# Hybrid layer: FFN, windowed attention with gated recurrence, second FFN

A Trainium2 kernel in Tile, and a series of changes to it. Each change is traced through the code, then its result is given.

The kernel runs one layer on 512 tokens of width 1024: a gated FFN, a mixer that gates windowed attention and a linear recurrence, and a second FFN, each post-normalized and added to the residual `h`. TensorE multiplies operands that are mostly split into a high and a low `F32R` part, and accumulates in eight PSUM banks under the tag `ps`. Weights, activations and temporaries rotate through `NSLOT` = 42 SBUF slots under the tag `slot`; `dma_to` issues the weight DMAs ahead of use. Every normalization goes through `rstd_of`, which turns a sum of squares into a reciprocal root with ScalarE's `Sqrt`, VectorE's reciprocal and one Newton step, in small tiles tagged by width. `later` and `point` place deferred work in program order, and the framework derives the waits from the tracked reads and writes of each tile.

## The inputs

The reference program's inputs, by name, type and shape:

~~~text
x: float32 [1, 512, 1024]
ffn1_pre_g: float32 [1, 1024]
ffn1_w1: float32 [1, 1024, 2816]
ffn1_w3: float32 [1, 1024, 2816]
ffn1_w2: float32 [1, 2816, 1024]
ffn1_post_g: float32 [1, 1024]
mix_pre_g: float32 [1, 1024]
w_in: float32 [1, 1024, 3584]
conv_w: float32 [1, 4, 1024]
conv_b: float32 [1, 1024]
rg_a_w: float32 [1, 16, 64, 64]
rg_a_b: float32 [1, 1024]
rg_x_w: float32 [1, 16, 64, 64]
rg_x_b: float32 [1, 1024]
lru_lambda: float32 [1, 1024]
w_lru_out: float32 [1, 1024, 1024]
attn_sinks: float32 [1, 16]
rel_bias: float32 [32, 16]
w_attn_out: float32 [1, 1024, 1024]
w_gate: float32 [1, 1024, 2048]
b_gate: float32 [1, 2048]
w_o: float32 [1, 1024, 1024]
mix_post_g: float32 [1, 1024]
ffn2_pre_g: float32 [1, 1024]
ffn2_w1: float32 [1, 1024, 2816]
ffn2_w3: float32 [1, 1024, 2816]
ffn2_w2: float32 [1, 2816, 1024]
ffn2_post_g: float32 [1, 1024]
~~~

## The kernel

This version passes the check below.

~~~python
from contextlib import ExitStack
import numpy as np
import concourse.bass as bass
import concourse.tile as tile
from concourse import mybir
from concourse._compat import with_exitstack
from concourse.masks import make_identity
F32 = mybir.dt.float32
F32R = mybir.dt.float32r
AF = mybir.ActivationFunctionType
ALU = mybir.AluOpType
P = 128
SEQ = 512
D = 1024
KT = D // P
D_FF = 2816
FT = D_FF // P
NT = SEQ // P
N_HEADS = 16
N_KV = 4
HD = 64
N_BUCKETS = 32
EPS = 1e-6
NEG = -1e30
NREL = 383
V_CW, V_CB, V_BA, V_BX, V_LAM, V_BG, V_G1, V_SINK, V_N = 0, 32, 40, 48, 56, 64, 80, 88, 104
def _onehot():
    oh = np.zeros((N_BUCKETS, NREL + 1), np.float32)
    for c in range(NREL):
        rel = c - 255
        n = abs(rel)
        if n < 8:
            b = n
        else:
            b = 8
            while b < 15 and n * n >= 64 << (b - 7):
                b += 1
        oh[b + (16 if rel > 0 else 0), c] = 1.0
    return oh
@with_exitstack
def hybrid_layer(ctx: ExitStack, tc: tile.TileContext, a: dict, out: bass.AP):
    nc = tc.nc
    act, dve, pool, pe, sp = nc.scalar, nc.vector, nc.gpsimd, nc.tensor, nc.sync
    cp = ctx.enter_context(tc.tile_pool(name="cp", bufs=1))
    sm = ctx.enter_context(tc.tile_pool(name="sm", bufs=4))
    sb = ctx.enter_context(tc.tile_pool(name="sb", bufs=NSLOT))
    pp = ctx.enter_context(tc.tile_pool(name="pp", bufs=8, space=bass.MemoryType.PSUM))
    uid = [0]
    def slot(shape, dt=F32, name="s"):
        uid[0] += 1
        return sb.tile(shape, dt, tag="slot", name=f"{name}_{uid[0]}")
    def bank(name="ps"):
        uid[0] += 1
        return pp.tile([P, 512], F32, tag="ps", name=f"{name}_{uid[0]}")
    def small(w, name="m", bufs=4):
        uid[0] += 1
        return sm.tile([P, w], F32, tag=f"sm{w}", name=f"{name}_{uid[0]}", bufs={1: 11, 4: 12}.get(w, bufs))
    def f32(ap):
        return ap.bitcast(F32)
    ident = cp.tile([P, P], F32, name="ident")
    vec = cp.tile([P, V_N], F32, name="vec")
    chalf = cp.tile([P, KT], F32, name="chalf")
    cneg = cp.tile([P, KT], F32, name="cneg")
    bhalf = cp.tile([P, 4 * KT + 8], F32, name="bhalf")
    cp.tile([P, 192], F32, name="gap")
    sm.tile([P, 256], F32, name="gap2", bufs=1)
    uT = cp.tile([P, 2, KT, SEQ], F32R, name="uT")
    h = {}
    h_scr = tc.dram_tile([NT, P, D], F32, name="h_scr")
    def h_load(src):
        for t in range(NT):
            h[t] = slot([P, D], name="h")
            sp.dma_start(out=h[t], in_=src[t])
    order = []
    def want(name, n):
        order.extend((name, i) for i in range(n))
    paired = set()
    def want_ffn(na, nb, n):
        for i in range(n):
            order.extend([(na, i), (nb, i)])
        for i in range(n, FT, 2):
            paired.update(range(len(order), len(order) + 4))
            order.extend([(na, i), (na, i + 1), (nb, i), (nb, i + 1)])
    want_ffn("w1a", "w3a", NC1)
    want("w2a", FT)
    order += [("xr", i) for i in range(8)]
    order += [("wg", i) for i in range(8)]
    order += [("wk", 0), ("wk", 1), ("wv", 0), ("wv", 1)]
    order += [("wq", 0), ("wq", 1)]
    order += [("xg", i) for i in range(8)]
    att_units = [("lru", 0), ("wq", 2), ("wq", 3), ("lru", 1), ("wq", 4), ("wq", 5), ("lru", 2), ("lru", 3)]
    att_units += [("wq", 6), ("lru", 4), ("wq", 7), ("lru", 5), ("lru", 6), ("lru", 7)]
    att_units += [("wg", i) for i in range(8, 16)]
    order += att_units
    order += [("wao", i) for i in range(8)]
    want("wo", 8)
    want_ffn("w1b", "w3b", NC2)
    want("w2b", FT)
    st = {"dma": 0, "split": 0, "get": 0}
    raws, pairs = {}, {}
    def dma_to(n):
        while st["dma"] < min(n, len(order)):
            nm, i = order[st["dma"]]
            r = slot([P, D], name=f"raw_{nm}{i}")
            sp.dma_start(out=r, in_=a[nm][i * P : (i + 1) * P, :])
            raws[st["dma"]] = r
            st["dma"] += 1
    def split_to(n):
        while st["split"] < min(n, len(order)) and st["split"] not in paired:
            k = st["split"]
            dma_to(k + 1)
            r = raws.pop(k)
            hi = slot([P, D], F32R, name="whi")
            lo = slot([P, D], F32R, name="wlo")
            act.activation(hi, r, AF.Copy)
            dve.tensor_tensor(out=lo, in0=r, in1=f32(hi), op=ALU.subtract)
            pairs[k] = (hi, lo)
            st["split"] += 1
    def get(nm, i, ahead=2, rawahead=3):
        k = st["get"]
        assert order[k] == (nm, i), (order[k], nm, i)
        dma_to(k + 1 + ahead)
        split_to(k + 1 + ahead)
        dma_to(st["split"] + rawahead)
        st["get"] += 1
        return pairs.pop(k)
    due = []
    now = [0]
    def later(n, fn, rank=1):
        uid[0] += 1
        due.append((now[0] + n, rank, uid[0], fn))
    def point(flush=False):
        now[0] += 1
        while True:
            first = min((d[0] for d in due), default=None)
            if first is None or (first > now[0] and not flush):
                return
            item = min(d for d in due if d[0] == first) if flush else min((d for d in due if d[0] <= now[0]), key=lambda d: d[1:])
            due.remove(item)
            item[3]()
    def split2(hi, lo, src):
        act.activation(hi, src, AF.Copy)
        dve.tensor_tensor(out=lo, in0=src, in1=f32(hi), op=ALU.subtract)
    def mm_feat(ps, w, c0=0, c1=SEQ, xh=None, xl=None):
        wh, wl = w
        for k in range(KT):
            s = slice(k * P, (k + 1) * P)
            h_ = uT[:, 0, k, c0:c1] if xh is None else xh[k][:, c0:c1]
            l_ = uT[:, 1, k, c0:c1] if xl is None else xl[k][:, c0:c1]
            pe.matmul(ps[:, c0:c1], wh[:, s], h_, start=k == 0, stop=False)
            pe.matmul(ps[:, c0:c1], wl[:, s], h_, start=False, stop=False)
            pe.matmul(ps[:, c0:c1], wh[:, s], l_, start=False, stop=k == KT - 1)
            if c1 - c0 == SEQ and k % 4 == 3:
                point()
    def unit(nm, i, **kw):
        w = get(nm, i)
        ps = bank("f")
        mm_feat(ps, w, **kw)
        return ps
    def mm_tok(acc, x, t, w, first, last, ns=(0, 1)):
        wh, wl = w
        c = slice(t * P, (t + 1) * P)
        for n in ns:
            s = slice(n * 512, (n + 1) * 512)
            pe.matmul(acc[n], x[:, 0, c], wh[:, s], start=first, stop=False)
            pe.matmul(acc[n], x[:, 0, c], wl[:, s], start=False, stop=False)
            pe.matmul(acc[n], x[:, 1, c], wh[:, s], start=False, stop=last)
    def rstd_of(ssq, scale=1.0, during=lambda: None):
        n = ssq.shape[-1]
        w = 1 if n == 2 else n
        v, q, r, e, r2 = (small(w, x) for x in ("v", "q", "r", "e", "r2"))
        if n == 2:
            dve.tensor_scalar(out=v, in0=ssq[:, 0:1], scalar1=ssq[:, 1:2], scalar2=D * EPS, op0=ALU.add, op1=ALU.add)
        else:
            dve.tensor_scalar(out=v, in0=ssq, scalar1=D * EPS, scalar2=None, op0=ALU.add)
        act.activation(q, v, AF.Sqrt)
        during()
        dve.reciprocal(r, q)
        if w == 1:
            dve.scalar_tensor_tensor(out=e, in0=r, scalar=v, in1=r, op0=ALU.mult, op1=ALU.mult)
        else:
            dve.tensor_tensor(out=e, in0=r, in1=r, op=ALU.mult)
            dve.tensor_tensor(out=e, in0=e, in1=v, op=ALU.mult)
        s = scale * D**0.5
        dve.tensor_scalar(out=e, in0=e, scalar1=-0.5 * s, scalar2=1.5 * s, op0=ALU.mult, op1=ALU.add)
        dve.tensor_tensor(out=r2, in0=r, in1=e, op=ALU.mult)
        return r2
    def bcast(name):
        t = slot([P, D], name=f"bc_{name}")
        src = a[name]
        pool.dma_start(out=t, in_=bass.AP(tensor=src.tensor, offset=src.offset, ap=[[0, P], [1, D]]))
        return t
    def post_norm(acc, t, gpost, scale, dst, after=None):
        ss = small(2, "ss")
        fg = slot([P, D], name="fg")
        junk = slot([P, D], name="junk")
        cs = [slice(n * 512, (n + 1) * 512) for n in range(2)]
        for n, c in enumerate(cs):
            act.activation(junk[:, c], acc[n], AF.Square, accum_out=ss[:, n : n + 1])
        dve.tensor_tensor(out=fg[:, cs[0]], in0=acc[0], in1=gpost[:, cs[0]], op=ALU.mult)
        r = rstd_of(ss, scale, lambda: dve.tensor_tensor(out=fg[:, cs[1]], in0=acc[1], in1=gpost[:, cs[1]], op=ALU.mult))
        for n in range(2):
            c = slice(n * 512, (n + 1) * 512)
            dve.scalar_tensor_tensor(out=dst[:, c], in0=fg[:, c], scalar=r, in1=h[t][:, c], op0=ALU.mult, op1=ALU.add)
            if after:
                after(n, c)
    def norms(acc, t, gpost, scale, gpre, spill):
        hg = slot([P, D], name="hg")
        junk = slot([P, D], name="junk")
        ss = small(2, "ss")
        def half(n, c):
            act.activation(junk[:, c], h[t][:, c], AF.Square, accum_out=ss[:, n : n + 1])
            dve.tensor_tensor(out=hg[:, c], in0=h[t][:, c], in1=gpre[:, c], op=ALU.mult)
        post_norm(acc, t, gpost, scale, h[t], half)
        if spill:
            sp.dma_start(out=h_scr[t], in_=h.pop(t))
        r = rstd_of(ss)
        dve.tensor_scalar(out=hg[:, :512], in0=hg[:, :512], scalar1=r, scalar2=None, op0=ALU.mult)
        act.activation(hg[:, 512:], hg[:, 512:], AF.Copy, scale=r)
        return hg
    def transpose_mm(hg):
        banks = []
        for half in range(2):
            ps = bank("tr")
            for k in range(4):
                kk = half * 4 + k
                pe.transpose(ps[:, k * P : (k + 1) * P], hg[:, kk * P : (kk + 1) * P], ident)
            banks.append(ps)
        return banks
    def transpose_out(banks, t, xf=None):
        c = slice(t * P, (t + 1) * P)
        for half, ps in enumerate(banks):
            ks = slice(half * 4, half * 4 + 4)
            v = ps.rearrange("p (k c) -> p k c", k=4)
            act.activation(uT[:, 0, ks, c], v, AF.Copy)
            dve.tensor_tensor(out=uT[:, 1, ks, c], in0=v, in1=f32(uT[:, 0, ks, c]), op=ALU.subtract)
        if xf:
            transpose_xf(banks, t, xf)
    def transpose_xf(banks, t, xf):
        for half, ps in enumerate(banks):
            v = ps.rearrange("p (k c) -> p k c", k=4)
            act.activation(xf[half, t // 2][:, :, (t % 2) * P : (t % 2 + 1) * P], v, AF.Copy)
    def tok_gemm(nm, xs, n, R, gpost_name, scale, gpre_name, first, x_to=None, xf=None, spill=False):
        F = n - R
        acc = {}
        w = {}
        def accs(t):
            if t not in acc:
                acc[t] = [bank("acc"), bank("acc")]
            return acc[t]
        pre = min(2, F)
        x_to = x_to or (lambda k: None)
        for k in range(pre):
            x_to(k + 1)
            w[k] = get(nm, k, ahead=pre - k + 1)
        if pre:
            for tt in ((0, 1), (2, 3)):
                for k in range(pre):
                    for t in tt:
                        mm_tok(accs(t), xs[k], t, w[k], k == 0, False)
                        if t % 2:
                            point()
        for k in range(pre, F):
            x_to(k + 2)
            w[k] = get(nm, k, ahead=2 + (R - 2) * (k + 1) // F)
            for t in range(NT):
                mm_tok(accs(t), xs[k], t, w[k], k == 0, False)
                if t % 2:
                    point()
        point(True)
        for k in range(F, n):
            x_to(k + 1)
            w[k] = get(nm, k, ahead=max(0, n - 1 - k), rawahead=2)
        gpost = bcast(gpost_name)
        gpre = bcast(gpre_name) if gpre_name else None
        us, trs = {}, {}
        split_to(st["get"] + len(first))
        dma_to(st["split"] + 2)
        for t in range(NT):
            for ns in ((0,), (1,)):
                for k in range(F, n):
                    mm_tok(accs(t), xs[k], t, w[k], k == 0, k == n - 1, ns)
            if not gpre_name:
                o = slot([P, D], name="o")
                def store(nn, c, t=t, o=o):
                    sp.dma_start(out=out[t * P : (t + 1) * P, c], in_=o[:, c])
                post_norm(acc[t], t, gpost, scale, o, store)
                continue
            if t == NT - 1:
                break
            if t >= 1:
                trs[t - 1] = transpose_mm(us[t - 1])
            if t == NT - 2:
                transpose_out(trs[t - 1], t - 1)
            us[t] = norms(acc[t], t, gpost, scale, gpre, spill)
            if t == NT - 2 and xf:
                transpose_xf(trs[t - 1], t - 1, xf)
            elif t == 1:
                transpose_out(trs[t - 1], t - 1, xf)
        if not gpre_name:
            return
        t = NT - 1
        ws, bs = [], []
        for i, key in enumerate(first):
            ws.append(get(*key, ahead=len(first) - 1 - i, rawahead=2))
            bs.append(bank("f"))
            mm_feat(bs[i], ws[i], 0, 256)
            if i == 0:
                tr = transpose_mm(us[t - 1])
                us[t] = norms(acc[t], t, gpost, scale, gpre, spill)
                transpose_out(tr, t - 1, xf)
        transpose_out(transpose_mm(us[t]), t, xf)
        get_ahead()
        for w_, b in zip(ws, bs):
            mm_feat(b, w_, 256, 512)
        return bs
    def get_ahead():
        split_to(st["get"] + 2)
        dma_to(st["split"] + 3)
    def silu_mul(ps1, ps3, R=None):
        t = slot([P, 2, SEQ], name="sw")
        if R is None:
            act.activation(t[:, 0, :], ps1, AF.Silu)
            dve.tensor_tensor(out=t[:, 1, :], in0=ps3, in1=t[:, 0, :], op=ALU.mult)
        else:
            dve.tensor_tensor(out=t[:, 0, :], in0=ps1, in1=R, op=ALU.mult)
            dve.tensor_tensor(out=t[:, 1, :], in0=ps3, in1=R, op=ALU.mult)
            act.activation(t[:, 0, :], t[:, 0, :], AF.Silu)
            dve.tensor_tensor(out=t[:, 1, :], in0=t[:, 1, :], in1=t[:, 0, :], op=ALU.mult)
        return t[:, 1, :]
    class Hidden:
        def __init__(self):
            self.f, self.t, self.done = [], {}, 0
        def to(self, n):
            while self.done < min(n, len(self.f)):
                hT = slot([P, 2, SEQ], F32R, name="hT")
                split2(hT[:, 0, :], hT[:, 1, :], self.f[self.done])
                self.f[self.done] = None
                self.t[self.done] = hT
                self.done += 1
        def __getitem__(self, k):
            return self.t[k]
    QH = 4 * P
    def mm_s(wa, x, ps, more=False):
        wh, wl = wa
        for k in range(4):
            s = slice(k * P, (k + 1) * P)
            xh, xl = x(0, k), x(1, k)
            first = k == 0 and not more
            pe.matmul(ps, wh[:, s], xh, start=first, stop=False, skip_group_check=True)
            pe.matmul(ps, wl[:, s], xh, start=False, stop=False, skip_group_check=True)
            pe.matmul(ps, wh[:, s], xl, start=False, stop=k == 3, skip_group_check=True)
        point()
    class Pairs:
        def __init__(self, na, nb, f0, X, hid):
            self.jobs = [(nm, f) for f in range(f0, FT, 2) for nm in (na, nb)]
            self.na, self.X, self.hid = na, X, hid
            self.k0 = order.index((na, f0))
            self.w, self.c1 = {}, {}
        def raws(self, m):
            k = self.k0 + 2 * len(self.jobs)
            dma_to(min(self.k0 + 2 * m + 2, k) + max(0, m + 1 - len(self.jobs)))
        def prep(self, m, i):
            if m >= len(self.jobs):
                return
            k = self.k0 + 2 * m
            if i == 0:
                self.raws(m)
                s12, s34 = slot([P, 2 * QH], name="S12"), slot([P, 2 * QH], name="S34")
                self.w[m] = {"r": (raws.pop(k), raws.pop(k + 1)), "s": (s12, s34)}
            W = self.w[m]
            (ra, rb), (s12, s34) = W["r"], W["s"]
            a11, a12, a21, a22 = ra[:, :QH], ra[:, QH:], rb[:, :QH], rb[:, QH:]
            def both(src, w=2 * QH):
                hi = slot([P, w], F32R, name="whi")
                lo = slot([P, w], F32R, name="wlo")
                split2(hi, lo, src)
                return hi, lo
            def halves(p, a, b):
                W[a] = p[0][:, :QH], p[1][:, :QH]
                W[b] = p[0][:, QH:], p[1][:, QH:]
            if i == 0:
                pool.tensor_tensor(out=s12[:, :QH], in0=a21, in1=a22, op=ALU.add)
                pool.tensor_tensor(out=s12[:, QH:], in0=s12[:, :QH], in1=a11, op=ALU.subtract)
                pool.tensor_tensor(out=s34[:, QH:], in0=a12, in1=s12[:, QH:], op=ALU.subtract)
                pool.tensor_tensor(out=s34[:, :QH], in0=a11, in1=a21, op=ALU.subtract)
            elif i == 1:
                halves(both(ra), "a11", "a12")
            elif i == 2:
                halves(both(s12), "s1", "s2")
            elif i == 3:
                halves(both(s34), "s3", "s4")
            elif i == 4:
                t = slot([P, 2, QH], F32R, name="w22")
                split2(t[:, 0, :], t[:, 1, :], a22)
                W["a22"] = t[:, 0, :], t[:, 1, :]
                del W["r"], W["s"]
        def run(self, tail):
            X = self.X
            assert st["get"] == st["split"] == self.k0, (st, self.k0)
            st["get"] = st["split"] = self.k0 + 2 * len(self.jobs)
            last = lambda: None
            for n, (nm, f) in enumerate(self.jobs):
                W = self.w.pop(n)
                first = nm == self.na
                tmp = slot([P, 4, 256], name="ct")
                q1, q5, u, v = (tmp[:, i, :] for i in range(4))
                c = slot([P, 2, SEQ], name="cc")
                if first:
                    self.c1[f] = c
                bu, bx, bc = (bank("c")[:, :256] for _ in range(3))
                mm_s(W["a11"], X["b11"], bu)
                act.activation(q1, bu, AF.Copy)
                mm_s(W["s1"], X["t1"], bx)
                act.activation(q5, bx, AF.Copy)
                last()
                self.prep(n + 1, 1)
                mm_s(W["s2"], X["t2"], bu, True)
                del W["s1"], W["s2"]
                act.activation(u, bu, AF.Copy)
                if n == len(self.jobs) - 1:
                    tail()
                self.prep(n + 1, 2)
                mm_s(W["a12"], X["b21"], bc)
                del W["a11"], W["a12"]
                dve.tensor_tensor(out=c[:, 0, :256], in0=bc, in1=q1, op=ALU.add)
                mm_s(W["s4"], X["b22"], bx, True)
                dve.tensor_tensor(out=c[:, 0, 256:], in0=bx, in1=u, op=ALU.add)
                self.prep(n + 1, 3)
                mm_s(W["s3"], X["t3"], bu, True)
                del W["s3"], W["s4"]
                act.activation(v, bu, AF.Copy)
                dve.tensor_tensor(out=c[:, 1, 256:], in0=v, in1=q5, op=ALU.add)
                if first:
                    act.activation(c[:, 0, :], c[:, 0, :], AF.Silu)
                    act.activation(c[:, 1, 256:], c[:, 1, 256:], AF.Silu)
                else:
                    c1 = self.c1[f]
                    dve.tensor_tensor(out=c1[:, 0, :], in0=c1[:, 0, :], in1=c[:, 0, :], op=ALU.mult)
                    dve.tensor_tensor(out=c1[:, 1, 256:], in0=c1[:, 1, 256:], in1=c[:, 1, 256:], op=ALU.mult)
                self.prep(n + 1, 4)
                self.prep(n + 2, 0)
                self.raws(n + 3)
                def last(W=W, bu=bu, c=c, f=f, first=first):
                    mm_s(W.pop("a22"), X["t4"], bu, True)
                    if first:
                        act.activation(c[:, 1, :256], bu, AF.Silu)
                    else:
                        c1 = self.c1.pop(f)
                        dve.tensor_tensor(out=c1[:, 1, :256], in0=bu, in1=c1[:, 1, :256], op=ALU.mult)
                        self.hid.f += [c1[:, 0, :], c1[:, 1, :]]
            last()
    raw = slot([P, D], name="raw_first")
    hi, lo = slot([P, D], F32R, name="whi"), slot([P, D], F32R, name="wlo")
    pairs[0] = (hi, lo)
    st["dma"] = st["split"] = 1
    parts = (slice(0, 2 * P), slice(2 * P, D))
    xts = [slot([P, 2, SEQ], name="xt") for _ in range(KT // 2)]
    def load_x(k):
        sp.dma_start(out=xts[k // 2][:, k % 2, :], in_=a["xT"][k * P : (k + 1) * P, :])
    warm = slot([P, 512], F32R, name="warm")
    dve.memset(f32(warm), 0.0)
    psw = bank("w")
    for _ in range(WARM):
        pe.matmul(psw, warm[:, :P], warm, start=True, stop=True)
    sp.dma_start(out=vec, in_=a["vec"])
    sp.dma_start(out=raw[:, parts[0]], in_=a["w1a"][0:P, parts[0]])
    load_x(0)
    load_x(1)
    sp.dma_start(out=raw[:, parts[1]], in_=a["w1a"][0:P, parts[1]])
    for k in range(2, KT):
        load_x(k)
    dma_to(4)
    h_load([a["x"][t * P : (t + 1) * P, :] for t in range(NT)])
    make_identity(nc, ident)
    ones = slot([P, P], name="ones")
    pool.memset(ones, 1.0)
    for k in range(KT):
        if k in (0, 2):
            c = parts[k // 2]
            act.activation(hi[:, c], raw[:, c], AF.Copy)
            dve.tensor_tensor(out=lo[:, c], in0=raw[:, c], in1=f32(hi[:, c]), op=ALU.subtract)
        g = vec[:, V_G1 + k : V_G1 + k + 1]
        xk = xts[k // 2][:, k % 2, :]
        act.activation(uT[:, 0, k, :], xk, AF.Copy, scale=g)
        dve.scalar_tensor_tensor(out=uT[:, 1, k, :], in0=xk, scalar=g, in1=f32(uT[:, 0, k, :]), op0=ALU.mult, op1=ALU.subtract)
    ps = [unit("w1a", 0), unit("w3a", 0), unit("w1a", 1)]
    s4 = small(NT, "s4")
    for t in range(NT):
        junk = slot([P, D], name="junk")
        act.activation(junk, h[t], AF.Square, accum_out=s4[:, t : t + 1])
    r = rstd_of(s4)
    dgs = slot([P, NT, P], name="dgs")
    for t in range(NT):
        dve.tensor_scalar(out=dgs[:, t, :], in0=ident, scalar1=r[:, t : t + 1], scalar2=None, op0=ALU.mult)
    ps.append(unit("w3a", 1))
    Rb = slot([P, SEQ], name="Rb")
    psr = bank("r")
    for t in range(NT):
        pe.matmul(psr[:, t * P : (t + 1) * P], ones, dgs[:, t, :], start=True, stop=True)
    act.activation(Rb, psr, AF.Copy)
    hid = Hidden()
    hid.f = [silu_mul(ps[0], ps[1], Rb), silu_mul(ps[2], ps[3], Rb)]
    def softplus():
        lam = vec[:, V_LAM : V_LAM + KT]
        z = [small(KT, "z", 5) for _ in range(5)]
        act.activation(z[0], lam, AF.Abs)
        act.activation(z[1], z[0], AF.Exp, scale=-1.0)
        dve.tensor_scalar(out=z[2], in0=z[1], scalar1=2.0, scalar2=None, op0=ALU.add)
        dve.reciprocal(z[2], z[2])
        dve.tensor_tensor(out=z[1], in0=z[1], in1=z[2], op=ALU.mult)
        dve.tensor_tensor(out=z[2], in0=z[1], in1=z[1], op=ALU.mult)
        dve.tensor_scalar(out=z[3], in0=z[2], scalar1=1.0 / 17, scalar2=1.0 / 15, op0=ALU.mult, op1=ALU.add)
        for c in (13, 11, 9, 7, 5, 3, 1):
            dve.tensor_tensor(out=z[3], in0=z[3], in1=z[2], op=ALU.mult)
            dve.tensor_scalar(out=z[3], in0=z[3], scalar1=1.0 / c, scalar2=None, op0=ALU.add)
        dve.tensor_tensor(out=z[3], in0=z[3], in1=z[1], op=ALU.mult)
        dve.tensor_scalar(out=z[4], in0=lam, scalar1=-1.0, scalar2=0.0, op0=ALU.mult, op1=ALU.max)
        dve.scalar_tensor_tensor(out=z[3], in0=z[3], scalar=2.0, in1=z[4], op0=ALU.mult, op1=ALU.add)
        dve.tensor_scalar(out=chalf, in0=z[3], scalar1=2.0, scalar2=None, op0=ALU.mult)
        dve.tensor_scalar(out=cneg, in0=z[3], scalar1=-4.0, scalar2=None, op0=ALU.mult)
        dve.tensor_scalar(out=bhalf, in0=vec[:, V_BA : V_BG + 16], scalar1=0.5, scalar2=None, op0=ALU.mult)
    oh = slot([N_BUCKETS, NREL + 1 + N_HEADS], name="oh")
    pool.dma_start(out=oh[:, : NREL + 1], in_=a["onehot"])
    pool.dma_start(out=oh[:, NREL + 1 :], in_=a["rel_bias"])
    pse = bank("e")
    pe.matmul(pse[:N_HEADS, : NREL + 1], oh[:, NREL + 1 :], oh[:, : NREL + 1], start=True, stop=True)
    erow = slot([N_HEADS, NREL + 1], name="erow")
    dve.tensor_copy(erow, pse[:N_HEADS, : NREL + 1])
    scr = tc.dram_tile([N_HEADS, P, NREL], F32, name="bias_scr")
    ev = erow[:, :NREL]
    pool.dma_start(out=scr, in_=bass.AP(tensor=ev.tensor, offset=ev.offset, ap=[ev.ap[0], [0, P], ev.ap[1]]))
    def swiglu_units(na, nb, f0, f1, hid, R=None):
        for f in range(f0, f1):
            p1, p3 = unit(na, f), unit(nb, f)
            later(1, lambda p1=p1, p3=p3: hid.f.append(silu_mul(p1, p3, R)))
    def uview(hh, th):
        return lambda e, k: uT[:, e, 4 * hh + k, th * 256 : th * 256 + 256]
    def pair_view(p):
        return lambda e, k: p[e][:, k, :]
    def sums(xf):
        t = [slot([P, 4, 256], name="T") for _ in range(4)]
        pool.tensor_tensor(out=t[2], in0=xf[1, 1], in1=xf[0, 1], op=ALU.subtract)
        dve.tensor_tensor(out=t[0], in0=xf[0, 1], in1=xf[0, 0], op=ALU.subtract)
        dve.tensor_tensor(out=t[1], in0=xf[1, 1], in1=t[0], op=ALU.subtract)
        dve.tensor_tensor(out=t[3], in0=xf[1, 0], in1=t[1], op=ALU.subtract)
        return t
    def to_slots(src):
        p = slot([P, 4, 256], F32R, name="Xh"), slot([P, 4, 256], F32R, name="Xl")
        split2(p[0], p[1], src)
        return pair_view(p)
    def to_uT(src, hh, th):
        v = [uT[:, e, 4 * hh : 4 * hh + 4, th * 256 : th * 256 + 256] for e in range(2)]
        split2(v[0], v[1], src)
        return uview(hh, th)
    X1, xn, tn = {}, {(hh, th): slot([P, 4, 256], name="xn") for hh in range(2) for th in range(2)}, []
    def norm_x(k):
        for th in range(2):
            c = slice(th * 256, th * 256 + 256)
            dve.scalar_tensor_tensor(
                out=xn[k // 4, th][:, k % 4, :], in0=xts[k // 2][:, k % 2, c],
                scalar=vec[:, V_G1 + k : V_G1 + k + 1], in1=Rb[:, c], op0=ALU.mult, op1=ALU.mult)
    for k in range(KT):
        later(2 + k // 2, lambda k=k: norm_x(k))
    later(6, lambda: xts.clear())
    later(6, lambda: tn.extend(sums(xn)))
    later(7, lambda: X1.update(b11=to_slots(xn[0, 0])))
    later(9, lambda: X1.update(t1=to_slots(tn[0])))
    later(11, lambda: X1.update(t2=to_slots(tn[1])))
    pairs_a = Pairs("w1a", "w3a", NC1, X1, hid)
    end = 2 * 2 * (NC1 - 2)
    for i, at_ in enumerate((end - 8, end - 5, end - 4, end - 3, end - 2)):
        later(at_, lambda i=i: pairs_a.prep(0, i))
    later(end - 1, lambda: pairs_a.prep(1, 0))
    swiglu_units("w1a", "w3a", 2, NC1, hid, Rb)
    point(True)
    X1["b21"] = to_uT(xn[1, 0], 1, 0)
    X1["b22"] = to_uT(xn[1, 1], 1, 1)
    X1["t3"] = to_uT(tn[2], 0, 1)
    X1["t4"] = to_uT(tn[3], 0, 0)
    tn.clear()
    xn.clear()
    def w2_ahead():
        hid.to(1)
        split_to(st["split"] + 1)
        hid.to(2)
        split_to(st["split"] + 1)
    pairs_a.run(w2_ahead)
    X1 = pairs_a = None
    later(10, softplus)
    bs = tok_gemm("w2a", hid, FT, RF, "ffn1_post_g", 0.5, "mix_pre_g", [("xr", i) for i in range(4)], hid.to, spill=True)
    hid = None
    def rg_load(nm):
        r = slot([P, KT, P], name="rgraw")
        pool.memset(r, 0.0)
        v = a[nm].rearrange("(i two) p q -> two p i q", two=2)
        pool.dma_start(out=r[0:64, :, 0:64], in_=v[0])
        pool.dma_start(out=r[64:128, :, 64:128], in_=v[1])
        hi = slot([P, KT, P], F32R, name="rghi")
        lo = slot([P, KT, P], F32R, name="rglo")
        act.activation(hi, r, AF.Copy)
        dve.tensor_tensor(out=lo, in0=r, in1=f32(hi), op=ALU.subtract)
        return hi, lo
    rga, rgx = rg_load("rg_a_w"), rg_load("rg_x_w")
    def vcol(base, i):
        return vec[:, base + i : base + i + 1]
    def hcol(base, i):
        return bhalf[:, base - V_BA + i : base - V_BA + i + 1]
    def conv(ps, i):
        s0 = slot([P, 2, SEQ], name="xc_t")
        lru[i] = s0
        xc = s0[:, 0, :]
        act.activation(xc, ps, AF.Identity, scale=vcol(V_CW, 24 + i), bias=vcol(V_CB, i))
        for sh in (1, 2, 3):
            dve.scalar_tensor_tensor(
                out=xc[:, sh:], in0=ps[:, : SEQ - sh], scalar=vcol(V_CW, 8 * (3 - sh) + i),
                in1=xc[:, sh:], op0=ALU.mult, op1=ALU.add)
    def rg_gates(i):
        s0 = lru[i]
        s1 = slot([P, 2, SEQ], name="ig_e")
        lru[i] = (s0, s1)
        xs = slot([P, 2, SEQ], F32R, name="xcs")
        xc, t, ig = s0[:, 0, :], s0[:, 1, :], s1[:, 0, :]
        split2(xs[:, 0, :], xs[:, 1, :], xc)
        def products():
            pr, pi = bank("r"), bank("i")
            for ps, (wh, wl) in ((pr, rga), (pi, rgx)):
                pe.matmul(ps, wh[:, i, :], xs[:, 0, :], start=True, stop=False)
                pe.matmul(ps, wh[:, i, :], xs[:, 1, :], start=False, stop=False)
                pe.matmul(ps, wl[:, i, :], xs[:, 0, :], start=False, stop=True)
            def gates():
                act.activation(t, pr, AF.Tanh, scale=0.5, bias=hcol(V_BA, i))
                act.activation(ig, pi, AF.Tanh, scale=0.5, bias=hcol(V_BX, i))
                dve.scalar_tensor_tensor(out=ig, in0=ig, scalar=1.0, in1=xc, op0=ALU.add, op1=ALU.mult)
            later(1, gates, 2)
        later(RG_LAG, products)
    def rg_decay(i):
        s0, s1 = lru[i]
        t, ig, e = s0[:, 1, :], s1[:, 0, :], s1[:, 1, :]
        act.activation(e, t, AF.Exp, scale=cneg[:, i : i + 1], bias=cneg[:, i : i + 1])
        act.activation(t, t, AF.Tanh, scale=chalf[:, i : i + 1], bias=chalf[:, i : i + 1])
        def factors():
            dve.scalar_tensor_tensor(out=ig, in0=e, scalar=1.0, in1=ig, op0=ALU.add, op1=ALU.mult)
            dve.scalar_tensor_tensor(out=e, in0=e, scalar=1.0, in1=t, op0=ALU.add, op1=ALU.mult)
            dve.tensor_scalar(out=e, in0=e, scalar1=-1.0, scalar2=1.0, op0=ALU.mult, op1=ALU.add)
        later(1, factors, 3)
    def rg_scan(i):
        s0, s1 = lru[i]
        t, ig, a_ = s0[:, 1, :], s1[:, 0, :], s1[:, 1, :]
        act.activation(t, t, AF.Sqrt, scale=0.25)
        def scan():
            dve.tensor_tensor(out=ig, in0=t, in1=ig, op=ALU.mult)
            dve.tensor_tensor_scan(t, a_, ig, 0.0, op0=ALU.mult, op1=ALU.add)
            lru[i] = s0
        later(SCAN_LAG[i], scan, 3)
    lru = {}
    for i, p in enumerate(CONV_AT):
        later(p, lambda i=i: conv(xr_ps[i], i))
    for i, p in enumerate(RG_AT):
        later(p, lambda i=i: rg_gates(i))
    for i in range(8):
        later(DECAY_AT[i], lambda i=i: rg_decay(i), 3)
        later(SCAN_AT[i], lambda i=i: rg_scan(i), 3)
    xr_ps = dict(enumerate(bs))
    for i in range(4, 8):
        xr_ps[i] = unit("xr", i)
    gz = {}
    def gate_out(i, ps):
        if i % 2 == 0:
            gz[i // 2] = slot([P, 2, SEQ], name="g")
        act.activation(gz[i // 2][:, i % 2, :], ps, AF.Tanh, scale=0.5, bias=hcol(V_BG, i))
    for i in range(8):
        ps = unit("wg", i)
        later(1, lambda i=i, ps=ps: gate_out(i, ps))
    KS = {}
    def k_out(i, ps):
        ks = {r0: slot([P, 2, SEQ], F32R, name="KS") for r0 in (0, 64)}
        for r0, k_ in ks.items():
            act.activation(k_[0:64, 0, :], ps[r0 : r0 + 64, :], AF.Copy)
            act.activation(k_[64:128, 0, :], ps[r0 : r0 + 64, :], AF.Copy)
        for r0, k_ in ks.items():
            dve.tensor_tensor(out=k_[r0 : r0 + 64, 1, :], in0=ps[r0 : r0 + 64, :], in1=f32(k_[r0 : r0 + 64, 0, :]), op=ALU.subtract)
        for r0, k_ in ks.items():
            o0 = 64 - r0
            act.activation(k_[o0 : o0 + 64, 1, :], f32(k_[r0 : r0 + 64, 1, :]), AF.Copy)
            KS[2 * i + r0 // 64] = k_
    for i in range(2):
        ps = unit("wk", i)
        later(1, lambda i=i, ps=ps: k_out(i, ps))
    wv = [get("wv", i) for i in range(2)]
    V2 = [slot([P, 2, N_KV, 2, HD], F32R, name="V") for _ in range(2)]
    def v_out(t, o):
        v = o.rearrange("p (g d) -> p g d", g=N_KV)
        split2(V2[t // 2][:, t % 2, :, 0, :], V2[t // 2][:, t % 2, :, 1, :], v)
    for t in range(NT):
        ps = bank("v")
        c = slice(t * P, (t + 1) * P)
        o = ps[:, :256]
        for k in range(KT):
            wh, wl = wv[k // 4]
            s = slice((k % 4) * 256, (k % 4 + 1) * 256)
            pe.matmul(o, uT[:, 0, k, c], wh[:, s], start=k == 0, stop=False)
            pe.matmul(o, uT[:, 0, k, c], wl[:, s], start=False, stop=False)
            pe.matmul(o, uT[:, 1, k, c], wh[:, s], start=False, stop=k == KT - 1)
        later(1, lambda t=t, o=o: v_out(t, o))
        point()
    QS = {}
    def q_out(i, ps):
        q_ = slot([P, 2, SEQ], F32R, name="QS")
        sc = HD ** -0.5
        for j, r0 in ((0, 0), (1, 64)):
            act.activation(q_[0:64, j, :], ps[r0 : r0 + 64, :], AF.Copy, scale=sc)
        for j, r0 in ((0, 0), (1, 64)):
            dve.scalar_tensor_tensor(out=q_[64:128, j, :], in0=ps[r0 : r0 + 64, :], scalar=sc, in1=f32(q_[0:64, j, :]), op0=ALU.mult, op1=ALU.subtract)
        QS[i] = q_
    for i in range(2):
        ps = unit("wq", i)
        later(1, lambda i=i, ps=ps: q_out(i, ps))
    ys = []
    def y_out(i, ps):
        t = slot([P, 2, SEQ], name="ge")
        act.activation(t[:, 0, :], ps, AF.Gelu_apprx_tanh)
        dve.tensor_tensor(out=t[:, 1, :], in0=t[:, 0, :], in1=lru.pop(i)[:, 1, :], op=ALU.mult)
        y = slot([P, 2, SEQ], F32R, name="y")
        split2(y[:, 0, :], y[:, 1, :], t[:, 1, :])
        ys.append(y)
    for i in range(8):
        ps = unit("xg", i)
        later(1, lambda i=i, ps=ps: y_out(i, ps))
    def ya_out(i, ps):
        m = gz[i // 2][:, i % 2, :]
        dve.scalar_tensor_tensor(out=m, in0=m, scalar=1.0, in1=ps, op0=ALU.add, op1=ALU.mult)
    BT, OH, OL, at = {}, {}, {}, {}
    def bias_load(g):
        BT[g] = slot([P, 4, 256], name="BT")
        for hh in range(4):
            s = scr[4 * g + hh]
            pool.dma_start(out=BT[g][:, hh, :], in_=bass.AP(tensor=s.tensor, offset=s.offset + 127, ap=[[NREL - 1, P], [1, 256]]))
        pool.memset(BT[g][0:64, :, 192:256], NEG)
        pool.memset(BT[g][64:128, :, 0:64], NEG)
    def att_s(g, j):
        n = 256 if j else 128
        k0 = (j - 1) * P if j else 0
        b0 = 256 - n
        pt = slot([P, 4, 256], name="P")
        m, ng, d, es = (small(4, x) for x in ("m", "ng", "d", "es"))
        sk = vec[:, V_SINK + 4 * g : V_SINK + 4 * g + 4]
        pss = []
        for hp in range(2):
            ps = bank("s")
            for hh in range(2):
                x = 2 * hp + hh
                o = ps[:, hh * 256 : hh * 256 + n]
                lq = QS[2 * g + x // 2][:, x % 2, j * P : (j + 1) * P]
                pe.matmul(o, lq, KS[g][:, 0, k0 : k0 + n], start=True, stop=False)
                pe.matmul(o, lq, KS[g][:, 1, k0 : k0 + n], start=False, stop=True)
            pss.append(ps)
        def scores():
            for x in range(4):
                dve.tensor_tensor_reduce(
                    out=pt[:, x, b0:256], in0=pss[x // 2][:, (x % 2) * 256 : (x % 2) * 256 + n], in1=BT[g][:, x, b0:256],
                    scale=1.0, scalar=sk[:, x : x + 1], op0=ALU.add, op1=ALU.max, accum_out=m[:, x : x + 1])
            dve.tensor_scalar(out=ng, in0=m, scalar1=-1.0, scalar2=None, op0=ALU.mult)
            dve.tensor_tensor(out=es, in0=sk, in1=m, op=ALU.subtract)
        def exps():
            for x in range(4):
                act.activation(pt[:, x, b0:256], pt[:, x, b0:256], AF.Exp, bias=ng[:, x : x + 1], accum_out=d[:, x : x + 1])
            act.activation(es, es, AF.Exp)
        def factors():
            dve.tensor_tensor(out=d, in0=d, in1=es, op=ALU.add)
            dve.reciprocal(d, d)
            for x in range(4):
                pool.tensor_scalar(out=pt[:, x, b0:256], in0=pt[:, x, b0:256], scalar1=d[:, x : x + 1], scalar2=None, op0=ALU.mult)
            at[(g, j)] = pt
        later(ATT_LAG[0], scores, 0)
        later(ATT_LAG[0], exps, 2)
        later(ATT_LAG[1], factors, 3)
        later(ATT_LAG[2], lambda: att_t(g, j))
    def att_t(g, j):
        pt = at.pop((g, j))
        kts = (0, 1) if j else (1,)
        PH = slot([P, 2, 512], F32R, name="PH")
        PL = slot([P, 2, 512], F32R, name="PL")
        pss = [bank("pt") for _ in kts]
        for ps, kt in zip(pss, kts):
            for x in range(4):
                pe.transpose(ps[:, x * P : (x + 1) * P], pt[:, x, kt * P : (kt + 1) * P], ident)
        def out():
            for ps, kt in zip(pss, kts):
                split2(PH[:, kt, :], PL[:, kt, :], ps)
        later(ATT_LAG[3], out)
        later(ATT_LAG[4], lambda: att_o(g, j, PH, PL, kts))
    def att_o(g, j, PH, PL, kts):
        if j == 0:
            OH[g] = slot([P, 2, SEQ], F32R, name="OH")
            OL[g] = slot([P, 2, SEQ], F32R, name="OL")
        ps = bank("o")
        for kt in kts:
            tk = j - 1 + kt
            v = V2[tk // 2][:, tk % 2, g, :, :]
            pe.matmul(ps, v, PH[:, kt, :], start=kt == kts[0], stop=False)
            pe.matmul(ps, v, PL[:, kt, :], start=False, stop=kt == 1)
        cq = slice(j * P, (j + 1) * P)
        def out():
            both = slot([P, 768], name="o")
            lo = both[0:64, :512]
            if j % 2:
                dve.tensor_copy(lo, ps[64:128, :])
            else:
                act.activation(lo, ps[64:128, :], AF.Copy)
            o = both[:, 512:].rearrange("p (a q) -> p a q", a=2)
            hi_, lo_ = (x.rearrange("p (pr par q) -> p pr par q", pr=2, par=2) for x in (ps[0:64, :], lo))
            for par, r0 in ((0, 0), (1, 64)):
                dve.tensor_tensor(out=o[r0 : r0 + 64, :, :], in0=hi_[:, :, par, :], in1=lo_[:, :, par, :], op=ALU.add)
            later(1, lambda: split(o))
        def split(o):
            act.activation(OH[g][:, :, cq], o, AF.Copy)
            pool.tensor_tensor(out=OL[g][:, :, cq], in0=o, in1=f32(OH[g][:, :, cq]), op=ALU.subtract)
        later(ATT_LAG[5], out)
    steps = [(g, j) for g in range(N_KV) for j in range(4)]
    def emit_step(n):
        g, j = steps[n]
        if j == 0 and g + 1 < N_KV:
            bias_load(g + 1)
        att_s(g, j)
    w_lru = get("lru", 0)
    point(True)
    bias_load(0)
    for n in range(len(steps)):
        later(1 + int(n * ATT_STEP) + (n >= 4), lambda n=n: emit_step(n))
    for nm, i in att_units:
        if nm == "lru":
            w = get(nm, i) if i else w_lru
            ps = bank("f")
            mm_feat(ps, w, xh=[y[:, 0, :] for y in ys], xl=[y[:, 1, :] for y in ys])
            later(1, lambda i=i, ps=ps: ya_out(i, ps))
            if i == 7:
                ys.clear()
            continue
        ps = unit(nm, i)
        if nm == "wq":
            later(1, lambda i=i, ps=ps: q_out(i, ps))
        else:
            later(1, lambda i=i, ps=ps: gate_out(i, ps))
    w = get("wao", 0)
    point(True)
    xh = [OH[k // 2][:, k % 2, :] for k in range(KT)]
    xl = [OL[k // 2][:, k % 2, :] for k in range(KT)]
    mg = []
    def mg_out(i, ps):
        t = gz[4 + i // 2][:, i % 2, :]
        dve.scalar_tensor_tensor(out=t, in0=t, scalar=1.0, in1=ps, op0=ALU.add, op1=ALU.mult)
        dve.tensor_tensor(out=t, in0=t, in1=gz[i // 2][:, i % 2, :], op=ALU.add)
        m = slot([P, 2, SEQ], F32R, name="mg")
        act.activation(m[:, 0, :], t, AF.Copy, scale=0.5)
        dve.scalar_tensor_tensor(out=m[:, 1, :], in0=t, scalar=0.5, in1=f32(m[:, 0, :]), op0=ALU.mult, op1=ALU.subtract)
        mg.append(m)
    for i in range(8):
        if i:
            w = get("wao", i)
        ps = bank("f")
        mm_feat(ps, w, xh=xh, xl=xl)
        later(1, lambda i=i, ps=ps: mg_out(i, ps))
    del xh, xl, OH, OL, KS, QS, BT
    h_load([h_scr[t] for t in range(NT)])
    xf = {(hh, th): slot([P, 4, 256], name="xf") for hh in range(2) for th in range(2)}
    bs = tok_gemm("wo", mg, KT, RO, "mix_post_g", 1.0, "ffn2_pre_g", [("w1b", 0), ("w3b", 0), ("w1b", 1), ("w3b", 1)], xf=xf)
    hid = Hidden()
    X2, tn = {"b11": uview(0, 0), "b21": uview(1, 0), "b22": uview(1, 1)}, []
    later(1, lambda: hid.f.append(silu_mul(bs[0], bs[1])))
    later(2, lambda: hid.f.append(silu_mul(bs[2], bs[3])))
    later(1, lambda: tn.extend(sums(xf)))
    later(2, lambda: xf.clear())
    for i in range(3):
        later(2 + i, lambda i=i: X2.update({f"t{i + 1}": to_slots(tn[i])}))
    pairs_b = Pairs("w1b", "w3b", NC2, X2, hid)
    end = 2 * 2 * (NC2 - 2)
    for i, at_ in enumerate((end - 7, end - 4, end - 3, end - 2, end - 1)):
        later(at_, lambda i=i: pairs_b.prep(0, i))
    later(end, lambda: pairs_b.prep(1, 0))
    swiglu_units("w1b", "w3b", 2, NC2, hid)
    point(True)
    X2["t4"] = to_uT(tn[3], 0, 1)
    tn.clear()
    pairs_b.run(w2_ahead)
    X2 = pairs_b = None
    tok_gemm("w2b", hid, FT, RF, "ffn2_post_g", 0.5, None, [], hid.to)
CONV_AT = (0, 1, 2, 4, 5, 6, 8, 10)
RG_AT = (7, 11, 13, 15, 17, 19, 21, 23)
WARM = 9
ATT_STEP = 2.2
ATT_LAG = (1, 1, 4, 1, 3, 1)
RG_LAG = 2
DECAY_AT = (11, 15, 17, 19, 21, 23, 25, 27)
SCAN_AT = (29, 29, 30, 30, 31, 31, 32, 32)
SCAN_LAG = (1, 2, 2, 3, 3, 4, 4, 5)
NSLOT = 42
RF = 7
RO = 6
NC1 = 6
NC2 = 4
def _cols(w):
    k, f = w.shape
    return np.ascontiguousarray(w.reshape(k // P, P, f // P, P).transpose(2, 1, 0, 3)).reshape(-1, k)
def _chan(v):
    return v.reshape(-1, P).T
def kernel(**inputs):
    import concourse.bacc as _bacc
    from concourse.bass_utils import run_bass_kernel_spmd as _run
    i = {k: np.asarray(v) for k, v in inputs.items()}
    x = i["x"].reshape(SEQ, D)
    w_in = i["w_in"][0]
    wv = w_in[:, 1280:1536].reshape(2, 4, P, 256).transpose(0, 2, 1, 3).reshape(2 * P, D)
    vec = np.concatenate(
        [
            _chan(i["conv_w"][0]), _chan(i["conv_b"][0]), _chan(i["rg_a_b"][0]), _chan(i["rg_x_b"][0]),
            _chan(i["lru_lambda"][0]), _chan(i["b_gate"][0]), _chan(i["ffn1_pre_g"][0]),
            np.broadcast_to(i["attn_sinks"][0], (P, N_HEADS)),
        ],
        axis=1,
    )
    host = {
        "x": x, "xT": x.T, "vec": vec, "onehot": _onehot(), "rel_bias": i["rel_bias"],
        "w1a": _cols(i["ffn1_w1"][0]), "w3a": _cols(i["ffn1_w3"][0]), "w2a": i["ffn1_w2"][0],
        "wq": _cols(w_in[:, :1024]), "wk": _cols(w_in[:, 1024:1280]), "wv": wv,
        "xr": _cols(w_in[:, 1536:2560]), "xg": _cols(w_in[:, 2560:]),
        "rg_a_w": i["rg_a_w"][0], "rg_x_w": i["rg_x_w"][0],
        "lru": _cols(i["w_lru_out"][0]), "wao": _cols(i["w_attn_out"][0]), "wg": _cols(i["w_gate"][0]),
        "wo": i["w_o"][0],
        "w1b": _cols(i["ffn2_w1"][0]), "w3b": _cols(i["ffn2_w3"][0]), "w2b": i["ffn2_w2"][0],
        "ffn1_post_g": i["ffn1_post_g"][0], "mix_pre_g": i["mix_pre_g"][0], "mix_post_g": i["mix_post_g"][0],
        "ffn2_pre_g": i["ffn2_pre_g"][0], "ffn2_post_g": i["ffn2_post_g"][0],
    }
    nc = _bacc.Bacc("TRN2", target_bir_lowering=False, num_devices=1)
    arrays, aps = {}, {}
    for name, v in host.items():
        v = np.ascontiguousarray(v)
        arrays[f"in_{name}_dram"] = v
        aps[name] = nc.dram_tensor(f"in_{name}_dram", v.shape, mybir.dt.from_np(v.dtype), kind="ExternalInput").ap()
    out = nc.dram_tensor("out_0_dram", (SEQ, D), F32, kind="ExternalOutput").ap()
    with tile.TileContext(nc) as tc:
        with tc.manual_schedule():
            hybrid_layer(tc, aps, out)
    r = _run(nc, [arrays], core_ids=[0])
    return r.results[0]["out_0_dram"].reshape(1, SEQ, D)
~~~

## The check

Each version is built for the chip and then run in the instruction-level simulator with its race detector on. The run must end, and the outputs must be finite and agree with the reference within bounds. A version can fail by a data race (a PSUM bank conflict among them), a semaphore race, a deadlock, NaN or inf, wrong values, a read of memory that it has not written, or a refusal by the build. The simulator fills memory that was never written with NaN and refuses most reads of bytes that still belong to an earlier tile. Tile gives a tile its slot at its first write; tiles of one tag take their slots in the order in which the code first writes them, while other ready work may be reordered; a deadlock over slots is found when the kernel is built.

## Change 1, to the kernel above

~~~diff
--- before.py
+++ after.py
@@ -181,8 +181,7 @@
         else:
             dve.tensor_tensor(out=e, in0=r, in1=r, op=ALU.mult)
             dve.tensor_tensor(out=e, in0=e, in1=v, op=ALU.mult)
-        s = scale * D**0.5
-        dve.tensor_scalar(out=e, in0=e, scalar1=-0.5 * s, scalar2=1.5 * s, op0=ALU.mult, op1=ALU.add)
+        dve.tensor_scalar(out=e, in0=e, scalar1=-0.5 * scale, scalar2=1.5 * scale, op0=ALU.mult, op1=ALU.add)
         dve.tensor_tensor(out=r2, in0=r, in1=e, op=ALU.mult)
         return r2
     def bcast(name):
~~~

`rstd_of` now scales the Newton correction `e` by `scale` alone, where it formerly used `scale * D**0.5`. Two things are to be checked: whether `r2` equals `scale` over the root mean square, given what `v` holds, and whether every consumer of `r2` (`Rb` through `dgs`, `dst` in `post_norm`, `hg` in `norms`) receives the factor it needs.

Every caller hands `rstd_of` a plain sum of squares: `accum_out=s4[:, t : t + 1]` sums 1024 squares, and the two columns of `ss` sum 512 each. `v` is that sum plus `D * EPS`, which is 1024 × (mean square + `EPS`). The `Sqrt` and `dve.reciprocal(r, q)` therefore make `r` = 1 / (32 · rms). `e` = r·r·v is 1 up to the error of the root, so the edited line leaves `e` = (1.5 − 0.5) · `scale`. The product `r2` is `scale` / (32 · rms), 1/32 of the normalization.

No consumer holds the missing 32. `dgs` multiplies `ident` by `r`, and the matmul with `ones` spreads it into `Rb`. `norms` multiplies `hg` by `r`, and `post_norm` writes `dst` as `fg` times `r` plus `h[t]`.

In the last `tok_gemm` that `dst` is `o`, which `store` sends to `out`. The second FFN's branch arrives there without the factor 32, beside a residual into which the first FFN and the mixer were added with the same shrunken factor. `out` is finite but wrong.

Verdict: it gives wrong values.

Result: the version gave wrong values.

~~~text
output 0 (1, 512, 1024): relative error 9.098e-01 (under 2e-2 is asked for); farthest at (0, 436, 673): -0.2335502803325653 for -11.30633544921875
~~~

## Change 2, to the kernel above

~~~diff
--- before.py
+++ after.py
@@ -167,22 +167,17 @@
             pe.matmul(acc[n], x[:, 1, c], wh[:, s], start=False, stop=last)
     def rstd_of(ssq, scale=1.0, during=lambda: None):
         n = ssq.shape[-1]
-        w = 1 if n == 2 else n
-        v, q, r, e, r2 = (small(w, x) for x in ("v", "q", "r", "e", "r2"))
-        if n == 2:
-            dve.tensor_scalar(out=v, in0=ssq[:, 0:1], scalar1=ssq[:, 1:2], scalar2=D * EPS, op0=ALU.add, op1=ALU.add)
-        else:
-            dve.tensor_scalar(out=v, in0=ssq, scalar1=D * EPS, scalar2=None, op0=ALU.add)
-        act.activation(q, v, AF.Sqrt)
+        v, s, r, e, r2 = (small(n, x) for x in ("v", "s", "r", "e", "r2"))
+        dve.tensor_scalar(out=v, in0=ssq, scalar1=1.0 / D, scalar2=EPS, op0=ALU.mult, op1=ALU.add)
+        act.activation(s, v, AF.Sqrt)
         during()
-        dve.reciprocal(r, q)
-        if w == 1:
+        dve.reciprocal(r, s)
+        if n == 1:
             dve.scalar_tensor_tensor(out=e, in0=r, scalar=v, in1=r, op0=ALU.mult, op1=ALU.mult)
         else:
             dve.tensor_tensor(out=e, in0=r, in1=r, op=ALU.mult)
             dve.tensor_tensor(out=e, in0=e, in1=v, op=ALU.mult)
-        s = scale * D**0.5
-        dve.tensor_scalar(out=e, in0=e, scalar1=-0.5 * s, scalar2=1.5 * s, op0=ALU.mult, op1=ALU.add)
+        dve.tensor_scalar(out=e, in0=e, scalar1=-0.5 * scale, scalar2=1.5 * scale, op0=ALU.mult, op1=ALU.add)
         dve.tensor_tensor(out=r2, in0=r, in1=e, op=ALU.mult)
         return r2
     def bcast(name):
@@ -198,7 +193,9 @@
         for n, c in enumerate(cs):
             act.activation(junk[:, c], acc[n], AF.Square, accum_out=ss[:, n : n + 1])
         dve.tensor_tensor(out=fg[:, cs[0]], in0=acc[0], in1=gpost[:, cs[0]], op=ALU.mult)
-        r = rstd_of(ss, scale, lambda: dve.tensor_tensor(out=fg[:, cs[1]], in0=acc[1], in1=gpost[:, cs[1]], op=ALU.mult))
+        s1 = small(1, "s1")
+        dve.tensor_tensor(out=s1, in0=ss[:, 0:1], in1=ss[:, 1:2], op=ALU.add)
+        r = rstd_of(s1, scale, lambda: dve.tensor_tensor(out=fg[:, cs[1]], in0=acc[1], in1=gpost[:, cs[1]], op=ALU.mult))
         for n in range(2):
             c = slice(n * 512, (n + 1) * 512)
             dve.scalar_tensor_tensor(out=dst[:, c], in0=fg[:, c], scalar=r, in1=h[t][:, c], op0=ALU.mult, op1=ALU.add)
@@ -214,7 +211,9 @@
         post_norm(acc, t, gpost, scale, h[t], half)
         if spill:
             sp.dma_start(out=h_scr[t], in_=h.pop(t))
-        r = rstd_of(ss)
+        s1 = small(1, "s1")
+        dve.tensor_tensor(out=s1, in0=ss[:, 0:1], in1=ss[:, 1:2], op=ALU.add)
+        r = rstd_of(s1)
         dve.tensor_scalar(out=hg[:, :512], in0=hg[:, :512], scalar1=r, scalar2=None, op0=ALU.mult)
         act.activation(hg[:, 512:], hg[:, 512:], AF.Copy, scale=r)
         return hg
~~~

`rstd_of` now works on the mean square plus `EPS` without `D**0.5`, and `post_norm` and `norms` first add the columns of `ss` into a new `s1`. Two things are to be checked: whether `v`, `e` and `r2` agree on one normalization for `s1` and for `s4`, and whether the eleven `sm1` buffers serve six width-1 tiles per call without a slot deadlock.

`post_norm` squares two 512-column halves into `ss[:, 0:1]` and `ss[:, 1:2]`, and `half` does the same for `norms`; the new adds put the 1024-element sum into `s1`. Each column of `s4` already holds such a sum. `v` is the sum times `1.0 / D` plus `EPS`, so `r` is 1 / rms with no 32 left over. `e` = r·r·v is 1 up to the root's error, by the fused line when `n == 1` and by two multiplies for `s4`. The correction turns it into `scale`, and `r2` is `scale` / rms in both cases. No caller passes two columns any more.

One `norms` writes twelve `sm1` tiles: `s1`, `v`, `s`, `r`, `e`, `r2`, twice. The first six have their last readers inside `post_norm`, ending with the two writes of `dst`, all before the second `s1` in program order. None of those readers needs a later `sm1` tile. At most six are needed together, so a twelfth write finds a slot among eleven whose readers can finish.

Verdict: it passes the check.

Result: the version passed the check.

## Change 3, to the kernel above

~~~diff
--- before.py
+++ after.py
@@ -198,7 +198,9 @@
         for n, c in enumerate(cs):
             act.activation(junk[:, c], acc[n], AF.Square, accum_out=ss[:, n : n + 1])
         dve.tensor_tensor(out=fg[:, cs[0]], in0=acc[0], in1=gpost[:, cs[0]], op=ALU.mult)
-        r = rstd_of(ss, scale, lambda: dve.tensor_tensor(out=fg[:, cs[1]], in0=acc[1], in1=gpost[:, cs[1]], op=ALU.mult))
+        s1 = small(1, "s1")
+        dve.tensor_tensor(out=s1, in0=ss[:, 0:1], in1=ss[:, 1:2], op=ALU.add)
+        r = rstd_of(s1, scale, lambda: dve.tensor_tensor(out=fg[:, cs[1]], in0=acc[1], in1=gpost[:, cs[1]], op=ALU.mult))
         for n in range(2):
             c = slice(n * 512, (n + 1) * 512)
             dve.scalar_tensor_tensor(out=dst[:, c], in0=fg[:, c], scalar=r, in1=h[t][:, c], op0=ALU.mult, op1=ALU.add)
~~~

`post_norm` now adds the two columns of `ss` into a one-column tile `s1` and passes that to `rstd_of`. Two things are to be checked: whether the branches of `rstd_of` taken for one column yield the full sum plus `D * EPS` in `v` and a correct `e`, and whether the eleven `sm1` buffers cover the added tile beside those still live.

The two `Square` activations write `ss[:, 0:1]` and `ss[:, 1:2]`, each over 512 columns, and the tracked read-after-write makes the add into `s1` wait for both. In `rstd_of`, `s1` gives `n` = 1, so `w` = 1 and the test `n == 2` fails. The other line forms `v` = `ssq` + `D * EPS`, the full 1024-element sum with the guard added once. `w == 1` then selects `scalar_tensor_tensor`, whose `scalar=v` is one column, and `e` = r·v·r is 1 up to the root's error. With `s = scale * D**0.5`, `r2` is `scale` · 32 / √v, which is `scale` / rms.

`post_norm` now writes six `sm1` tiles: `s1`, `v`, `q`, `r`, `e` and `r2`. The second call in `norms` passes the width-2 `ss` and writes five more, which makes eleven, the number of buffers. `s1` is last read by the line for `v`, and `r2` of `post_norm` by the writes of `dst`. When the next `post_norm` writes its `s1`, the slot it takes over has only earlier readers, so the wait ends.

Verdict: it passes the check.

Result: the version passed the check.

## Change 4, on top of change 3

~~~diff
--- before.py
+++ after.py
@@ -198,9 +198,7 @@
         for n, c in enumerate(cs):
             act.activation(junk[:, c], acc[n], AF.Square, accum_out=ss[:, n : n + 1])
         dve.tensor_tensor(out=fg[:, cs[0]], in0=acc[0], in1=gpost[:, cs[0]], op=ALU.mult)
-        s1 = small(1, "s1")
-        dve.tensor_tensor(out=s1, in0=ss[:, 0:1], in1=ss[:, 1:2], op=ALU.add)
-        r = rstd_of(s1, scale, lambda: dve.tensor_tensor(out=fg[:, cs[1]], in0=acc[1], in1=gpost[:, cs[1]], op=ALU.mult))
+        r = rstd_of(ss, scale, lambda: dve.tensor_tensor(out=fg[:, cs[1]], in0=acc[1], in1=gpost[:, cs[1]], op=ALU.mult))
         for n in range(2):
             c = slice(n * 512, (n + 1) * 512)
             dve.scalar_tensor_tensor(out=dst[:, c], in0=fg[:, c], scalar=r, in1=h[t][:, c], op0=ALU.mult, op1=ALU.add)
@@ -216,7 +214,9 @@
         post_norm(acc, t, gpost, scale, h[t], half)
         if spill:
             sp.dma_start(out=h_scr[t], in_=h.pop(t))
-        r = rstd_of(ss)
+        s1 = small(1, "s1")
+        dve.tensor_tensor(out=s1, in0=ss[:, 0:1], in1=ss[:, 1:2], op=ALU.add)
+        r = rstd_of(s1)
         dve.tensor_scalar(out=hg[:, :512], in0=hg[:, :512], scalar1=r, scalar2=None, op0=ALU.mult)
         act.activation(hg[:, 512:], hg[:, 512:], AF.Copy, scale=r)
         return hg
~~~

The separate add into `s1` moves from `post_norm`, which again passes `ss`, to the second normalization in `norms`. Two things are to be checked: whether both `half` accumulations into `ss` are complete when `s1` is formed and `rstd_of` adds `D * EPS` to it once, and whether the eleven `sm1` buffers hold the width-1 tiles of both `rstd_of` calls plus `s1`.

`post_norm` calls `after(n, c)` for n = 0 and 1, and each `half` squares 512 columns of `h[t]` into its own column of the `ss` that `norms` allocated. Both are traced before `post_norm` returns, and the add into `s1` reads both columns, so the tracked dependency makes it wait for the two accumulations. The spill DMA only reads `h[t]`. `s1` has one column, so `rstd_of` takes the line with `scalar1=D * EPS, scalar2=None` and adds the guard once. `w` = 1 selects the fused line for `e`, and `r2` = 32 / √v = 1 / rms. `post_norm` passes a two-column `ss`, for which `v` adds both columns and `D * EPS` in one instruction.

A `norms` call writes five `sm1` tiles in `post_norm` and then `s1` and five more: eleven, equal to the buffers. The first five are last read no later than the writes of `dst`, before `s1` exists. The next call's first `v` takes a slot whose readers all lie earlier and need no later `sm1` tile, so no write waits in a circle.

Verdict: it passes the check.

Result: the version passed the check.
